# A change to a kernel

A Trainium2 kernel in Tile for eight cores. Each change is traced through the code before it is run; then its result is given, and at the end why.

## The inputs

From the reference program:

~~~python
D_MODEL = 1024
BATCH = 1
SEQ = 256
DEPTH = 1
MLA_HEADS = 8
MLA_Q_LORA = 384
MLA_KV_LORA = 256
MLA_DN = 64
MLA_DR = 32
MLA_DV = 64
ROPE_THETA = 10000.0
Q_BLOCK = 128
SSM_HEADS = 16
SSM_HEAD_DIM = 64
SSM_D_INNER = SSM_HEADS * SSM_HEAD_DIM
SSM_GROUPS = 4
SSM_STATE = 64
SSM_CONV = 5
SSM_CHUNK = 128
SSM_CONV_DIM = SSM_D_INNER + 2 * SSM_GROUPS * SSM_STATE
CNV_CH = 512
CNV_WIDTH = 31
N_EXPERTS = 32
TOP_K = 4
D_FF = 1024
SWIGLU_LIMIT = 7.0
SWIGLU_ALPHA = 1.702
MOE_BLOCK = 128
DN_ALPHA = (2 * DEPTH) ** 0.25
DN_BETA = (8 * DEPTH) ** -0.25
IN_SIZES = (MLA_Q_LORA, MLA_KV_LORA, MLA_DR,
            SSM_D_INNER, SSM_CONV_DIM, 2 * SSM_HEADS,
            CNV_CH, CNV_CH,
            3 * D_MODEL)
N_IN = sum(IN_SIZES)
kernel_name = "hybrid_mla_ssd_conformer_moe_deepnorm"
~~~

## The kernel

This version passes the check below. Parts that the changes do not touch are left out, as marked.

~~~python
import ml_dtypes
import numpy as np
import concourse.bass as bass
from concourse import mybir
BF = mybir.dt.bfloat16
F32 = mybir.dt.float32
H = mybir.dt.float16
I32 = mybir.dt.int32
ALU = mybir.AluOpType
ACT = mybir.ActivationFunctionType
AX = mybir.AxisListType
EIGHT = ("core_a", "core_b", "hbm")
GROUPS = [list(range(8))]
ALPHA = 2.0 ** 0.25
C = 96
def input_shard_spec():
    s = EIGHT
    return {
        "mla_q_norm": (None, s), "mla_kv_norm": (None, s),
        "mla_w_uq": (None, None, s), "mla_w_ukv": (None, None, s),
        "w_br_attn": (None, None, s), "w_br_ssm": (None, None, s), "w_br_conv": (None, None, s),
        "ssm_dt_bias": (None, None, s), "ssm_a_log": (None, None, s), "ssm_d": (None, s), "ssm_norm": (None, s),
        "cnv_dw_w": (None, None, s), "cnv_dw_b": (None, s), "cnv_ln_g": (None, s), "cnv_ln_b": (None, s),
        "b_br_conv": (None, s), "w_out": (None, None, s),
        "moe_w_gate_up": (None, s, None, None), "moe_b_gate_up": (None, s, None),
        "moe_w_down": (None, s, None, None), "moe_b_down": (None, s, None),
    }
# ... lines 28 to 43 left out
def kernel(tc, ins, outs):
    nc = tc.nc
    v, sc, gp, pe, sy = nc.vector, nc.scalar, nc.gpsimd, nc.tensor, nc.sync
    cb_np, cf_np = _consts()
    cb_d, cf_d = nc.inline_tensor(cb_np, name="kconsts_b"), nc.inline_tensor(cf_np, name="kconsts_f")
    pid_g = gp.partition_id()
# ... lines 50 to 52 left out
    def mm(out, l, r, first, last):
        return pe.matmul(out, lhsT=l, rhs=r, start=first, stop=last)
    def gather(out, src):
        with tc.collective(replica_groups=GROUPS, shared_outs=[out[:]], sems=1) as cc:
            (r,) = cc.sems
            inc = cc.remote_dma_broadcast_einops(out[:], src[:], remote_sem=r, repeat="R p f -> S p R f")
            cc.wait_inc(r, inc, acquire=[out[:]])
    def payload(pool, n, name, tag=""):
        snd = pool.tile([128, n], I32, name=name + "s")
        rcv = pool.tile([128, 8, n], I32, name=name + "r", tag=tag or name + "r")
        return snd, rcv
    wp = tc.alloc_tile_pool(name="wp", bufs=2)
    cp = tc.alloc_tile_pool(name="cp", bufs=1)
    pp = tc.alloc_tile_pool(name="pp", bufs=8, space=bass.MemoryType.PSUM)
    psum = [pp]
    def ps(shape, dt=F32, name="ps", tag="ps"):
        return psum[-1].tile(shape, dt, name=name, tag=tag)
    def warm(n, l, r, after=None):
        o = ps([128, 512], name="warm")
        for _ in range(n):
            w = mm(o[:], l, r, True, True)
            if after is not None:
                tc.add_manual_dep(w.ins, after.ins.name,
                                  mybir.DependencyInfo(mybir.DependencyClass.Sync, mybir.DependencyReason.DATA), reason="clock")
    wgu, wdn = {}, {}
    def expert_tiles(e, pool):
        wgu[e] = pool.tile([128, 8, 2048], BF, name=f"wgu{e}", tag="wgu")
        wdn[e] = pool.tile([128, 8, 1024], BF, name=f"wdn{e}", tag="wdn")
    stream = []
    def paced(dst, src):
        d = sy.dma_start(out=dst, in_=src)
        shape = dst.shape
        size, run = 2, 2 * shape[-1]
        for n in shape:
            size *= n
        cost = size / (330e3 if run >= 512 else 180e3)
        k, tot = len(stream) - 1, 0.0
        while k >= 0 and tot < 2.7:
            tot += stream[k][1]
            k -= 1
        if k >= 0:
            tc.add_manual_dep(d.ins, stream[k][0].ins.name,
                              mybir.DependencyInfo(mybir.DependencyClass.Sync, mybir.DependencyReason.DATA),
                              reason="load stream depth")
        stream.append((d, cost))
    def load_gu(e, m, cuts=(0, 512, 1024)):
        src = ins["moe_w_gate_up"][0, e].rearrange("(k p) (n c) -> n p k c", p=128, n=2)
        dst = wgu[e][:].rearrange("p k (n c) -> n p k c", n=2)
        for lo, hi_, m_ in zip(cuts, cuts[1:], m):
            for k in range(0, 8, m_):
                for n in range(2):
                    paced(dst[n, :, k:k + m_, lo:hi_], src[n, :, k:k + m_, lo:hi_])
                    if later and m_ > 1:
                        row(*later.pop(0), sy)
    def load_dn(e, m=1, cols=(0, 1024)):
        src = ins["moe_w_down"][0, e].rearrange("(k p) c -> p k c", p=128)
        for lo, hi_ in zip(cols, cols[1:]):
            ks = list(range(0, 9, m)) if lo < 768 else [0, 4, 6, 8]
            for k, k1 in zip(ks, ks[1:]):
                paced(wdn[e][:, k:k1, lo:hi_], src[:, k:k1, lo:hi_])
    cb = cp.tile([128, 896], BF, name="cb")
    cf = cp.tile([128, 128], F32, name="cf")
    identb, triu, iota, triu_s, tril, negu, negl = (cb[:, 128 * q:128 * q + 128] for q in range(7))
    iota = iota[:, 0:C]
    onesb = cp.tile([128, 128], BF, name="onesb")
    half = cp.tile([128, 16], F32, name="half")
    eps5 = cp.tile([128, 1], F32, name="eps5")
    lnb = cp.tile([128, 3, 128], F32, name="lnb")
    vrd = cp.tile([16, 128], BF, name="vrd")
    x1own = cp.tile([128, 2, 128], F32, name="x1own")
    g4w = cp.tile([128, 8, 76], I32, name="g4w")
    g4x = cp.tile([128, 8, 128], I32, name="g4x")
    g4 = g4x[:].bitcast(BF)
    cst = cp.tile([128, 2, 32], F32, name="cst")
    gbc = cp.tile([128, 16], F32, name="gbc")
    bgc = cp.tile([128, 64], F32, name="bgc")
    bgr = cp.tile([64, 128], BF, name="bgr")
    yb0 = cp.tile([C + 4, 1024], BF, name="yb0")
    identh = cp.tile([128, 128], H, name="identh")
    pb = tc.alloc_tile_pool(name="pb", bufs=1, side="right")
    p1 = tc.alloc_tile_pool(name="p1", bufs=1)
    def T(shape, dt, name, tag=""):
        return p1.tile(shape, dt, name=name, tag=tag or name)
    def B(shape, dt, name, tag=""):
        return pb.tile(shape, dt, name=name, tag=tag or name)
# ... lines 138 to 144 left out
    vrc = B([128, 128], BF, "vrc")
    for q in (vra[:], vrx[:], vrw[:], vrb[:], vrc[:]):
        gp.memset(q, 0.0)
    grp_g = pid_g // 2
    def row(dst, src, eng=None):
        (eng or gp).dma_start(out=dst, in_=src)
    sy.dma_start(out=xsb[:, 0, :], in_=xv[:, 0, :])
    sc.dma_start(out=cb[:, 0:128], in_=cb_d[:, 0:128])
    sc.dma_start(out=xsb[:, 1, :], in_=xv[:, 1, :])
    pid = sy.partition_id()
# ... lines 155 to 168 left out
    sc.dma_start(out=cb[:, 128:384], in_=cb_d[:, 128:384])
# ... lines 170 to 213 left out
    for j in range(3):
        paced(wg[:, :, j, :], win[:, :, bass.ds(pid * 128 + 4288 + 1024 * j, 128)])
    wo = B([128, 8, 128], BF, "wo")
    paced(wo[:], ins["w_out"][0].rearrange("(r p) f -> p r f", p=128))
# ... lines 218 to 223 left out
    paced(rwb[:], ins["router_w"][0].rearrange("(p r) e -> p r e", r=8))
    row(gbb[:, 0, :], ins["ln1_g"][0].rearrange("(p r) -> p r", r=8), sy)
    row(gbb[:, 1, :], ins["ln1_b"][0].rearrange("(p r) -> p r", r=8), sy)
    rwo = B([128, 32], BF, "rwo")
    paced(rwo[:], ins["router_w"][0][bass.ds(pid * 128, 128), :])
    later = [(vrc[4:5, :], ins["ln1_g"][0:1, bass.ds(pid * 128, 128)]),
             (vrc[5:6, :], ins["ln1_b"][0:1, bass.ds(pid * 128, 128)]),
             (vrc[6:7, :], ins["ln2_g"][0:1, bass.ds(pid * 128, 128)]),
             (vrc[8:9, 0:32], ins["router_b"][0:1, :]),
             (vrd[0:8, :], ins["ln1_g"][0].rearrange("(r p) -> r p", p=128)),
             (vrd[8:16, :], ins["ln1_b"][0].rearrange("(r p) -> r p", p=128)),
             (bgr[:], ins["moe_b_gate_up"][0].rearrange("e (c p) -> (e c) p", p=128)),
             (yb0[C:C + 4, :], ins["moe_b_down"][0])]
    for e in range(2):
        expert_tiles(e, wp)
        load_gu(e, (2 - e, 1 + e))
        load_dn(e, 1 + e)
    def bcast(out, vr_, r, c0, n, first, last):
        return mm(out, identb[:, r:r + 1].to_broadcast([128, 128]), vr_[:, c0:c0 + n], first, last)
    def colbias(out, vr_, r, c0, m, n, first, last, unit=None):
        return mm(out, vr_[:, c0:c0 + m], (identb if unit is None else unit[:])[:, r:r + 1].to_broadcast([128, n]), first, last)
    order1 = tc.manual_schedule(engines={mybir.EngineType.PE, mybir.EngineType.DVE, mybir.EngineType.Activation})
    order1.__enter__()
    dum = T([128, 512], BF, "dum")
    v.memset(dum[:], 0.0)
    v.memset(onesb[:], 1.0)
    v.memset(half[:], -0.5)
    v.memset(eps5[:], 1e-5)
    v.memset(wc[:, :, 48:64], 0.0)
    pay0w, cew = payload(p1, 132, "pay0")
    pay0, ce = pay0w[:].bitcast(H), cew[:].bitcast(H)
    us = T([128, 288], H, "us")
    v.memset(pay0w[96:128, 0:128], 0)
    v.memset(us[:], 0.0)
    ubc, uxs = (T([128, 260], H, name) for name in ("ubc", "uxs"))
    for u in (ubc, uxs):
        v.memset(u[:, 0:2], 0.0)
        v.memset(u[:, 258:260], 0.0)
    warm(3, dum[:, 0:128], dum[:])
    xT = T([128, 8, 256], BF, "xT")
    px = [ps([128, 2, 256], BF, name="px") for _ in range(4)]
    for t in range(2):
        for k in range(8):
            pe.transpose(out=px[k // 2][:, k % 2, t * 128:(t + 1) * 128], in_=xsb[:, t, k * 128:(k + 1) * 128], identity=identb)
    for q in range(4):
        if q % 2 == 0:
            v.tensor_copy(out=xT[:, 2 * q:2 * q + 2, :], in_=px[q][:])
        else:
            sc.copy(out=xT[:, 2 * q:2 * q + 2, :], in_=px[q][:])
    v.tensor_copy(out=identh[:], in_=identb)
    ii = T([128, 64], BF, "ii")
    v.tensor_copy(out=ii[0:64, :], in_=identb[0:64, 0:64])
    v.tensor_copy(out=ii[64:128, :], in_=identb[64:128, 64:128])
    idhalf = T([128, 16], BF, "idhalf")
    v.tensor_scalar(out=idhalf[:], in0=identb[:, 0:16], scalar1=0.5, scalar2=None, op0=ALU.mult)
    def proj(w, m=128, last=True):
        o = ps([128, 256])
        for k in range(8):
            mm(o[0:m, :], w(k), xT[:, k, :], k == 0, last and k == 7)
        return o
    def rstd(dst, src, mul, eps):
        n = dst.shape[1]
        v.tensor_scalar(out=dst, in0=src, scalar1=mul, scalar2=eps, op0=ALU.mult, op1=ALU.add)
        return gp.tensor_tensor(out=dst, in0=dst, in1=half[:, 0:n], op=ALU.pow)
    csq = T([96, 256], BF, "csq")
    pc = proj(lambda k: wc[:, k, :], 96)
    pva = ps([128, 128], BF)
    pe.transpose(out=pva[:], in_=vra[:], identity=identb)
    va = T([128, 2], F32, "va")
    v.tensor_copy(out=va[:], in_=pva[:, 0:2])
    sc.activation(out=csq[:], in_=pc[0:96, :], func=ACT.Square, bias=va[0:96, 0:1])
    v.tensor_scalar(out=pay0[0:96, 0:256], in0=pc[0:96, :], scalar1=va[0:96, 0:1], scalar2=va[0:96, 1:2],
                    op0=ALU.add, op1=ALU.mult)
    warm(2, dum[:, 0:128], dum[:])
    wds = T([128, 8, 36], BF, "wds")
    v.tensor_copy(out=wds[:, :, 0:32], in_=wdk[:, :, 0:32])
    v.tensor_copy(out=wds[:, :, 32:36].rearrange("p k (d h) -> p k d h", d=2),
                   in_=wdk[:, :, 32:64].rearrange("p k (d h) -> p k d h", d=2)[:, :, :, bass.ds(pid_v * 2, 2)])
    pay0f = pay0w[:, 128:132].bitcast(F32).rearrange("p (t c) -> p c t", t=2)
    pst = [ps([128, 2]) for _ in range(2)]
    for c, (lo, n) in enumerate(((0, 48), (64, 32))):
        for t in range(2):
            mm(pst[c][:, t:t + 1], csq[lo:lo + n, t * 128:(t + 1) * 128], onesb[lo:lo + n, 0:1], True, True)
        v.tensor_copy(out=pay0f[:, c, :], in_=pst[c][:])
    gather(cew, pay0w)
    pb_ = ps([128, 10])
    bcast(pb_[:], vrx, 3, 0, 10, True, True)
    pk = ps([128, 2, 36])
    for t in range(2):
        for k in range(8):
            mm(pk[:, t, :], xT[:, k, t * 128:(t + 1) * 128], wds[:, k, :], k == 0, False)
        bcast(pk[:, t, :], vrx, 2, 0, 36, False, True)
    warm(3, dum[:, 0:128], dum[:])
    pvw = ps([128, 128], BF)
    pe.transpose(out=pvw[:], in_=vrw[:], identity=identb)
    dtb = T([128, 10], F32, "dtb")
    v.tensor_copy(out=dtb[:], in_=pb_[:])
    nA = T([128, 4], F32, "nA")
    sc.activation(out=nA[:], in_=dtb[:, 4:8], func=ACT.Exp)
    kd = T([128, 2, 36], F32, "kd")
    v.tensor_copy(out=kd[:], in_=pk[:])
    dt0 = T([128, 2, 4], F32, "dt0")
    v.tensor_tensor(out=dt0[:], in0=kd[:, :, 32:36], in1=dtb[:, 0:4].unsqueeze(1).to_broadcast([128, 2, 4]), op=ALU.add)
    dneg = T([128, 2, 4], F32, "dneg")
    v.scalar_tensor_tensor(out=dneg[:], in0=dt0[:], scalar=-1.0, in1=dt0[:], op0=ALU.mult, op1=ALU.min)
    sc.activation(out=dneg[:], in_=dneg[:], func=ACT.Exp)
    sc.activation(out=dneg[:], in_=dneg[:], func=ACT.Ln, bias=1.0)
# ... lines 331 to 341 left out
    sc.activation(out=ldt[:], in_=dt[:], func=ACT.Ln)
    sc.preload_act_table_set("exp_and_others")
    abc = T([128, 2, 4, 128], H, "abc")
    gp.tensor_copy(out=abc[:].rearrange("p a b c -> p (a b) c"),
                   in_=av[:].rearrange("p a b -> p (a b)").unsqueeze(2).to_broadcast([128, 8, 128]))
    gp.tensor_copy(out=xown[:], in_=xsb[:, :, bass.ds(pid_g * 128, 128)])
    gp.tensor_copy(out=xoT[:], in_=xT[:, bass.ds(pid_g, 1), :].rearrange("p a b -> p (a b)"))
# ... lines 349 to 358 left out
    th = p1.tile([128, 256], F32, name="th", tag="slt", bufs=2)
    sc.activation(out=th[:], in_=pg[:], func=ACT.Tanh, bias=vw[:, 18:19], scale=0.5)
    qk = T([128, 4, 96], H, "qk")
    cosb = cf[:, 0:64].rearrange("p (t c) -> p t c", t=2)
    sinb = cf[:, 64:128].rearrange("p (t c) -> p t c", t=2)
    def rope(dst, src, name):
        ra = T([128, 2, 32], F32, "ra" + name)
        rb = T([128, 2, 32], F32, "rb" + name)
        v.tensor_tensor(out=ra[:], in0=src, in1=cosb, op=ALU.mult)
        v.tensor_tensor(out=rb[:, :, 0:16], in0=src[:, :, 16:32], in1=sinb[:, :, 0:16], op=ALU.mult)
        v.tensor_tensor(out=rb[:, :, 16:32], in0=src[:, :, 0:16], in1=sinb[:, :, 16:32], op=ALU.mult)
        v.tensor_tensor(out=dst, in0=ra[:], in1=rb[:], op=ALU.add)
    pq = ps([128, 2, 224], name="pq")
    for t in range(2):
        for r in range(8):
            mm(pq[:, t, :], ce[0:96, r, t * 128:(t + 1) * 128], wqk[0:96, r, :], r == 0, r == 7)
    v.tensor_tensor(out=triu_s, in0=triu, in1=identb, op=ALU.subtract)
    v.tensor_scalar(out=negu, in0=triu, scalar1=1e30, scalar2=-1e30, op0=ALU.mult, op1=ALU.add)
    v.tensor_scalar(out=tril, in0=triu_s, scalar1=-1.0, scalar2=1.0, op0=ALU.mult, op1=ALU.add)
    v.tensor_scalar(out=negl, in0=triu_s, scalar1=-1e30, scalar2=None, op0=ALU.mult)
    st = T([128, 4], F32, "st")
    v.tensor_reduce(out=st[:], in_=cew[:, :, 128:132].bitcast(F32).rearrange("p r c -> p c r"), axis=AX.X, op=ALU.add)
    stv = st[:].rearrange("p (t c) -> p c t", t=2)
    rr_ = T([128, 2, 2], F32, "rr")
    v.tensor_scalar(out=rr_[:, 0, :], in0=stv[:, 0, :], scalar1=0.25, scalar2=96e-6, op0=ALU.mult, op1=ALU.add)
    v.tensor_scalar(out=rr_[:, 1, :], in0=stv[:, 1, :], scalar1=1.0 / 256, scalar2=1e-6, op0=ALU.mult, op1=ALU.add)
    rrf = rr_[:].rearrange("p a b -> p (a b)")
    gp.tensor_tensor(out=rrf, in0=rrf, in1=half[:, 0:4], op=ALU.pow)
    rq, rkv = rr_[:, 0, :], rr_[:, 1, :]
    rope(qk[:, 2:4, 64:96], kd[:, :, 0:32], "k")
    v.scalar_tensor_tensor(out=us[0:64, 15:271], in0=th[0:64, :], scalar=1.0, in1=pa[0:64, :], op0=ALU.add, op1=ALU.mult)
    v.scalar_tensor_tensor(out=us[64:128, 14:270], in0=th[64:128, :], scalar=1.0, in1=pa[64:128, :], op0=ALU.add, op1=ALU.mult)
    sc.copy(out=qk[:, 0:2, 0:64], in_=pq[:, :, 0:64])
    rope(qk[:, 0:2, 64:96], pq[:, :, 64:96], "q")
    pvt = ps([128, 128], BF)
    pe.transpose(out=pvt[:], in_=vrb[:], identity=identb)
    vc = T([128, 24], F32, "vc")
    v.tensor_copy(out=vc[:], in_=pvt[:, 0:24])
# ... lines 397 to 401 left out
    for eng, lo in ((gp, 0), (v, 5)):
# ... lines 403 to 408 left out
    def pre_conv(w, brow, u):
        o = proj(w)
        sc.activation(out=u[:, 2:258], in_=o[:], func=ACT.Identity, bias=vc[:, brow:brow + 1])
        return u
# ... lines 413 to 440 left out
    E = T([128, 2, 2, 384], F32, "E", tag="tga")
# ... lines 442 to 454 left out
        return gp.tensor_tensor(out=blk[:, 0:5:4], in0=blk[:, 0:5:4], in1=blk[:, 2:6:3], op=ALU.add)
# ... lines 456 to 473 left out
    def soft(t):
        tt = slice(t, t + 1)
        sc.activation(out=pr[:, t, :], in_=psc[t][:], func=ACT.Exp, bias=nmx[:, tt], scale=rq[:, tt], accum_out=sm[:, tt])
    soft(0)
    tbc = T([64, 2, 256], F32, "tbc", tag="d")
    sc.activation(out=tbc[:], in_=pbc[:], func=ACT.Tanh)
# ... lines 480 to 490 left out
    tc.add_manual_dep(decays(1).ins, rc_i.ins.name,
# ... lines 492 to 500 left out
    M = T([128, 2, 2, 256], BF, "M", tag="c")
# ... lines 502 to 507 left out
    txs = p1.tile([128, 256], F32, name="txs", tag="slt", bufs=2)
    sc.activation(out=txs[:], in_=pxs[:], func=ACT.Tanh)
# ... lines 510 to 513 left out
    tz = p1.tile([128, 256], F32, name="tz", tag="slt", bufs=2)
    sc.activation(out=tz[:], in_=pz[:], func=ACT.Tanh, scale=0.5)
# ... lines 516 to 519 left out
    ct = p1.tile([128, 256], F32, name="ct", tag="ct")
    ch = T([128, 256], F32, "ch")
    putv = put[hi].rearrange("p a b -> p (a b)")
    sc.activation(out=ct[hi], in_=putv, func=ACT.Tanh, scale=vh[hi, 10:11], bias=vh[hi, 11:12])
# ... lines 524 to 527 left out
    sc.copy(out=xst[:], in_=pxt[:])
# ... lines 529 to 546 left out
    sc.copy(out=pay1h[0:64, :], in_=pO[:])
# ... lines 548 to 551 left out
    sc.activation(out=ysq[:], in_=y1[:], func=ACT.Square)
# ... lines 553 to 564 left out
        sc.activation(out=gt[:, t, :, :].rearrange("p a b -> p (a b)"), in_=pgt[:], func=ACT.Tanh, scale=0.5)
    order1.__exit__(None, None, None)
    p1.release()
    w3 = tc.alloc_tile_pool(name="w3", bufs=1, reuse_waits="tile")
# ... lines 569 to 573 left out
    with tc.collective(replica_groups=GROUPS, shared_outs=[g1w[:], g1h[:]], sems=2) as cc:
        r1, r2 = cc.sems
        i1 = cc.remote_dma_broadcast_einops(g1w[:], pay1w[:], remote_sem=r1, repeat="R p f -> S p R f")
        i2 = cc.remote_dma_broadcast_einops(g1h[:], pay1h[:], remote_sem=r2, repeat="R p f -> S p R f")
        cc.wait_inc(r1, i1, acquire=[g1w[:]])
        rsum = B([128, 4, 2], F32, "rsum")
        g1s = g1w[:, :, 128:130].bitcast(F32)
        v.tensor_tensor(out=rsum[:], in0=g1s[:, 0:8:2, :], in1=g1s[:, 1:8:2, :], op=ALU.add)
        rs = B([128, 8], F32, "rs")
        rstd(rs[:], rsum[:].rearrange("p a b -> p (a b)"), 1.0 / 256, 4e-6)
        cc.wait_inc(r2, i2, acquire=[g1h[:]])
    pA = ps([128, 2, 128], name="pA")
    pC = ps([128, 2, 128], name="pC")
# ... lines 587 to 606 left out
        sc.activation(out=ms1[:, g, :], in_=pS[1][:, g, :], func=ACT.Copy, scale=rs[:, 2 * g + 1:2 * g + 2])
# ... lines 608 to 619 left out
    for t in range(2):
        pe.transpose(out=pmt[:, t * 128:(t + 1) * 128], in_=mb[:, t, :], identity=identh[:])
    pay2 = B([128, 256], H, "pay2")
    v.tensor_scalar(out=pay2[:], in0=pmt[:], scalar1=0.5, scalar2=None, op0=ALU.mult)
    g2 = B([128, 8, 256], H, "g2", tag="f")
    gather(g2, pay2)
    plb = ps([128, 512])
    for j in range(3):
        bcast(plb[:, 128 * j:128 * j + 128], vrc, 4 + j, 0, 128, True, True)
    sc.copy(out=lnb[:].rearrange("p a b -> p (a b)"), in_=plb[:, 0:384])
    pgb = ps([128, 144], BF)
    pe.transpose(out=pgb[:, 0:16], in_=vrd[0:16, :], identity=identb[0:16, 0:16])
    pe.transpose(out=pgb[:, 16:144], in_=vrc[:], identity=identb)
    v.tensor_copy(out=gbc[:], in_=pgb[:, 0:16])
    pbg = ps([128, 64], BF)
    pe.transpose(out=pbg[:], in_=bgr[:], identity=identb[0:64, 0:64])
    v.tensor_copy(out=bgc[:], in_=pbg[:])
    gown = B([128, 1], F32, "gown")
# ... lines 638 to 641 left out
    for q in range(2):
        for r in range(8):
            mm(pcs[:, q, :], gbb[:, q, r:r + 1].to_broadcast([128, 128]), rwb[:, r, :], r == 0, q == 0 and r == 7)
    bcast(pcs[:, 1, :], vrc, 8, 0, 32, False, True)
    v.tensor_copy(out=cst[:], in_=pcs[:])
    warm(7, identb, wbs[:, 0:4, :].rearrange("p a b -> p (a b)"))
    pmT = ps([128, 256], name="pmT")
    for r in range(8):
        mm(pmT[:], wo[:, r, :], g2[:, r, :], r == 0, r == 7)
    pm = ps([128, 2, 128], name="pm")
    for t in range(2):
        for r in range(8):
            mm(pm[:, t, :], g2[:, r, t * 128:(t + 1) * 128], wo[:, r, :], r == 0, r == 7)
    rT = B([128, 256], F32, "rT")
    v.scalar_tensor_tensor(out=rT[:], in0=xoT[:], scalar=ALPHA, in1=pmT[:], op0=ALU.mult, op1=ALU.add)
    rx = x1own
    v.scalar_tensor_tensor(out=rx[:], in0=xown[:], scalar=ALPHA, in1=pm[:], op0=ALU.mult, op1=ALU.add)
    plg = ps([128, 2, 32])
    for t in range(2):
        mm(plg[:, t, :], rT[:, t * 128:(t + 1) * 128], gwo[:], True, True)
    warm(10, identb, wbs[:, 0:4, :].rearrange("p a b -> p (a b)"))
    sc.copy(out=pay4x[:].bitcast(BF), in_=rx[:].rearrange("p a b -> p (a b)"))
    for t in range(2):
        v.bn_stats(out=pay4w[:, 64 + 6 * t:70 + 6 * t].bitcast(F32), in_=rx[:, t, :])
    v.tensor_copy(out=pay4w[:, 0:64].bitcast(F32), in_=plg[:].rearrange("p a b -> p (a b)"))
    with tc.collective(replica_groups=GROUPS, shared_outs=[g4w[:], g4x[:]], sems=2) as cc:
        r1, r2 = cc.sems
        i1 = cc.remote_dma_broadcast_einops(g4w[:], pay4w[:], remote_sem=r1, repeat="R p f -> S p R f")
        i2 = cc.remote_dma_broadcast_einops(g4x[:], pay4x[:], remote_sem=r2, repeat="R p f -> S p R f")
        cc.wait_inc(r1, i1, acquire=[g4w[:]])
        cc.wait_inc(r2, i2, acquire=[g4x[:]])
    order2.__exit__(None, None, None)
    order3 = tc.manual_schedule(engines={mybir.EngineType.PE, mybir.EngineType.DVE, mybir.EngineType.Activation, mybir.EngineType.SP})
# ... lines 675 to 679 left out
    p2 = tc.alloc_tile_pool(name="p2", bufs=1, side="right", reuse_waits="tile")
    T = lambda shape, dt, name, tag="": p2.tile(shape, dt, name=name, tag=tag or name)
    gb2 = T([128, 2, 1024], BF, "gb2")
    for q, name in enumerate(("ln2_g", "ln2_b")):
        paced(gb2[:, q, :], ins[name][0:1, :].to_broadcast([128, 1024]))
    g1st = g4w[:, :, 64:76].bitcast(F32)
    mu = T([128, 2, 2], F32, "mu1")
    ag = [v.bn_aggr(out=mu[:, t, :], in_=g1st[:, :, 6 * t:6 * t + 6]) for t in range(2)]
    warm(7, identb, cb[:, 0:512], ag[0])
    s1 = T([128, 2], F32, "s1")
    sc.activation(out=s1[:], in_=mu[:, :, 1], func=ACT.Sqrt, bias=eps5[:])
    lg = T([128, 2, 32], F32, "lg")
    v.tensor_reduce(out=lg[:].rearrange("p a b -> p (a b)"), in_=g4w[:, :, 0:64].bitcast(F32).rearrange("p r c -> p c r"),
                    axis=AX.X, op=ALU.add)
    nmu = T([128, 2, 2], F32, "nmu")
    v.tensor_scalar(out=nmu[:, 0, :], in0=mu[:, :, 0], scalar1=-1.0, scalar2=None, op0=ALU.mult)
    v.reciprocal(out=s1[:], in_=s1[:])
    v.tensor_tensor(out=nmu[:, 1, :], in0=nmu[:, 0, :], in1=s1[:], op=ALU.mult)
    for t in range(2):
        v.scalar_tensor_tensor(out=lg[:, t, :], in0=cst[:, 0, :], scalar=nmu[:, 0, t:t + 1], in1=lg[:, t, :], op0=ALU.mult, op1=ALU.add)
    for t in range(2):
        v.scalar_tensor_tensor(out=lg[:, t, :], in0=lg[:, t, :], scalar=s1[:, t:t + 1], in1=cst[:, 1, :], op0=ALU.mult, op1=ALU.add)
    x1n = T([128, 8, 2, 128], H, "x1n", tag="big0")
    sc.activation(out=x1n[:, :, 0, :], in_=g4[:, :, 0:128], func=ACT.Identity, scale=s1[:, 0:1], bias=nmu[:, 1, 0:1])
    sc.activation(out=x1n[:, :, 1, :], in_=g4[:, :, 128:256], func=ACT.Identity, scale=s1[:, 1:2], bias=nmu[:, 1, 1:2])
    m8 = T([128, 2, 8], F32, "m8")
    maskb = T([128, 2, 4], BF, "maskb")
    own = lg[:, :, bass.ds(pid_v * 4, 4)]
    for t in range(2):
        v.max(out=m8[:, t, :], in_=lg[:, t, :])
    v.tensor_tensor(out=maskb[:], in0=own, in1=m8[:, :, 3:4].to_broadcast([128, 2, 4]), op=ALU.is_ge)
    ppos = ps([128, 2, 4])
    mm(ppos[:, 0, :], triu_s, maskb[:, 0, :], True, True)
# ... lines 713 to 715 left out
    for t in range(2):
        mm(pct[:], onesb[:], maskb[:, t, :], t == 0, t == 1)
    warm(3, g4[:, 0, 0:128], g4[:, 1:3, 0:256])
    pos = T([128, 2, 4], F32, "pos")
    v.scalar_tensor_tensor(out=pos[:], in0=ppos[:], scalar=1.0, in1=maskb[:], op0=ALU.add, op1=ALU.mult)
    hb = tc.alloc_tile_pool(name="hb", bufs=2, side="right")
    def one_hot(es, r):
        n, e = len(es), es[0]
        S = hb.tile([128, 2, n, C], H, name=f"S{n}", tag=f"S{n}", bufs=2 if n > 1 else 1)
        for t in range(2):
            if r == 0:
                v.tensor_tensor(out=S[:, t], in0=iota.unsqueeze(1).to_broadcast([128, n, C]),
                                in1=pos[:, t, e:e + n].unsqueeze(2).to_broadcast([128, n, C]), op=ALU.is_equal)
            else:
                v.tensor_scalar(out=S[:, t, 0], in0=iota, scalar1=float(r * C), scalar2=pos[:, t, e:e + 1], op0=ALU.add, op1=ALU.is_equal)
        return S
    def gather_tokens(S, r):
        n = S.shape[2]
        xg = hb.tile([128, 8, n, C], H, name="xg", bufs=2) if r == 0 else T([128, 8, n, C], H, "xg1", tag="g5")
        for k in range(8):
            o = ps([128, n, C], name="oxg")
            for t in range(2):
                mm(o[:].rearrange("p a b -> p (a b)"), x1n[:, k, t, :], S[:, t].rearrange("p a b -> p (a b)"), t == 0, t == 1)
            if k % 2 == 0:
                v.tensor_scalar(out=xg[:, k], in0=o[:], scalar1=gbc[:, k:k + 1], scalar2=gbc[:, 8 + k:9 + k], op0=ALU.mult, op1=ALU.add)
            else:
                sc.activation(out=xg[:, k], in_=o[:], func=ACT.Identity, scale=gbc[:, k:k + 1], bias=gbc[:, 8 + k:9 + k])
        return [xg[:, :, i, :] for i in range(n)]
    def gated(e, S, i, bias=False):
        n = C + 4 if bias else C
        SG = hb.tile([128, 2, n], H, name=f"SG{n}", bufs=1 if bias else 3)
        for t in range(2):
            gp.tensor_scalar(out=SG[:, t, 0:C], in0=S[:, t, i], scalar1=Gh[:, t, e:e + 1], scalar2=None, op0=ALU.mult)
        if bias:
            gp.tensor_copy(out=SG[:, :, C:n], in_=G[:])
        return SG
    def turned(SG, r):
        n = SG.shape[2]
        g_ = hb.tile([n, 256], H, name=f"GT{n}{r > 0}", bufs=1 if r or n > C else 3)
        og = ps([n, 256], H, name="og")
        for t in range(2):
            pe.transpose(out=og[:, t * 128:(t + 1) * 128], in_=SG[:, t], identity=identh[:])
        sc.copy(out=g_[:], in_=og[:])
        return g_
    def up_tiles():
        return [hb.tile([128, 4, C], BF, name=n) for n in ("g_", "u_", "t_")]
# ... lines 762 to 764 left out
        def project():
            pgu[:] = [ps([128, w, C], name="pgu") for _ in range(2)]
            for i in range(2):
                for j in range(w):
                    c0 = 1024 * i + 128 * (j0 + j)
                    for k in range(8):
                        mm(pgu[i][:, j, :], wgu_[:, k, c0:c0 + 128], xg[:, k, :], k == 0, k == 7)
        def gate():
            for j in range(w):
                c = 16 * e + j0 + j
                v.tensor_scalar(out=g_[:, j, :], in0=pgu[0][:, j, :], scalar1=bgc[:, c:c + 1], scalar2=7.0, op0=ALU.add, op1=ALU.min)
        def act():
            sc.activation(out=t_, in_=g_, func=ACT.Tanh, scale=0.851)
            for j in range(w):
                c = 16 * e + j0 + j
                sc.activation(out=u_[:, j, :], in_=pgu[1][:, j, :], func=ACT.Identity, bias=bgc[:, c + 8:c + 9])
        def product():
            v.tensor_scalar(out=u_, in0=u_, scalar1=7.0, scalar2=-7.0, op0=ALU.min, op1=ALU.max)
            v.scalar_tensor_tensor(out=u_, in0=u_, scalar=1.0, in1=g_, op0=ALU.add, op1=ALU.mult)
            v.scalar_tensor_tensor(out=h_[:, j0:j0 + w, :], in0=t_, scalar=1.0, in1=u_, op0=ALU.add, op1=ALU.mult)
        return project, gate, act, product
    def up(e, q, xg, wgu_, h_):
        for step in up_steps(e, 4 * q, 4, xg, wgu_, h_):
            step()
    def down(yb, h_, wdn_):
        py = [ps([C, 512], name="py") for _ in range(2)]
        for j in range(8):
            for n in range(2):
                mm(py[n][:], h_[:, j, :], wdn_[:, j, n * 512:(n + 1) * 512], j == 0, j == 7)
        v.tensor_copy(out=yb[0:C, 0:512], in_=py[0][:])
        sc.copy(out=yb[0:C, 512:1024], in_=py[1][:])
        return yb
    def hidden():
        return hb.tile([128, 8, C], BF, name="h_")
    S01 = one_hot((0, 1), 0)
    XG = gather_tokens(S01, 0)
# ... lines 801 to 805 left out
    G = T([128, 2, 4], F32, "G")
    Gh = T([128, 2, 4], F32, "Gh")
    ovf = T([128, 2, 1024], BF, "ovf", tag="big1")
    gp.tensor_scalar(out=nm0[:], in0=m8[:, :, 0], scalar1=-1.0, scalar2=None, op0=ALU.mult)
    v.tensor_copy(out=ow[:], in_=own)
    sc.preload_act_table_set("exp_and_others")
    for t in range(2):
        sc.activation(out=e4[:, t, :], in_=m8[:, t, 0:4], func=ACT.Exp, bias=nm0[:, t:t + 1], accum_out=se[:, t:t + 1])
        sc.activation(out=G[:, t, :], in_=ow[:, t, :], func=ACT.Exp, bias=nm0[:, t:t + 1])
    cnt = T([128, 5], F32, "cnt")
    v.tensor_copy(out=cnt[:, 0:4], in_=pct[:])
    v.tensor_reduce(out=cnt[:, 4:5], in_=cnt[:, 0:4], axis=AX.X, op=ALU.max)
    cmi = T([128, 5], I32, "cmi")
    v.tensor_copy(out=cmi[:], in_=cnt[:])
    hs = [hidden() for _ in range(2)]
    up(0, 0, XG[0], wgu[0], hs[0])
    XG += gather_tokens(S23, 0)
    v.reciprocal(out=se[:], in_=se[:])
    for t in range(2):
        v.scalar_tensor_tensor(out=G[:, t, :], in0=G[:, t, :], scalar=se[:, t:t + 1], in1=maskb[:, t, :], op0=ALU.mult, op1=ALU.mult)
    v.tensor_scalar(out=Gh[:], in0=G[:], scalar1=0.5, scalar2=None, op0=ALU.mult)
    SGs = [gated(e, S01 if e < 2 else S23, e % 2, e == 0) for e in range(4)]
    for t in range(2):
        gp.tensor_scalar(out=x1own[:, t, :], in0=x1own[:, t, :], scalar1=mu[:, t, 0:1], scalar2=s1[:, t:t + 1], op0=ALU.subtract, op1=ALU.mult)
    gp.tensor_tensor(out=x1own[:], in0=x1own[:], in1=lnb[:, 0, :].unsqueeze(1).to_broadcast([128, 2, 128]), op=ALU.mult)
    x1a = T([128, 2, 128], H, "x1a")
    gp.tensor_tensor(out=x1own[:], in0=x1own[:], in1=lnb[:, 1, :].unsqueeze(1).to_broadcast([128, 2, 128]), op=ALU.add)
    gp.tensor_scalar(out=x1a[:], in0=x1own[:], scalar1=ALPHA, scalar2=None, op0=ALU.mult)
    up(0, 1, XG[0], wgu[0], hs[0])
    up(1, 0, XG[1], wgu[1], hs[1])
    ybs = [down(yb0, hs[0], wdn[0])]
    hs.append(hidden())
    up(1, 1, XG[1], wgu[1], hs[1])
    GTs = [turned(SGs[e], 0) for e in range(4)]
    for _ in range(2):
        warm(1, identb, cb[:, 0:512])
    up(2, 0, XG[2], wgu[2], hs[2])
    most = nc.values_load(cmi[0:1, 4:5], min_val=0, max_val=256)
    def yb_tile(r=0):
        return hb.tile([C, 1024], BF, name="yb", tag=f"yb{r > 0}", bufs=1 if r else 3)
# ... lines 846 to 848 left out
    psum.append(tc.alloc_tile_pool(name="pp2", bufs=4, space=bass.MemoryType.PSUM, reuse_waits="tile"))
    oc = [[ps([128, 512], name="oc", tag="oc") for n in range(2)] for t in range(2)]
    def combine(e, first, last):
        for n in range(2):
            for t in range(2):
                if e < 0:
                    mm(oc[t][n][:], identb, ovf[:, t, n * 512:(n + 1) * 512], first, last)
                else:
                    mm(oc[t][n][:], GTs[e][:, t * 128:(t + 1) * 128], ybs[e][:, n * 512:(n + 1) * 512], first, last)
# ... lines 858 to 860 left out
    with tc.If(most > C):
        gp.memset(ovf[:], 0.0)
        def overflow(e, r):
            S1 = one_hot([e], r)
            (xg,) = gather_tokens(S1, r)
            GT = turned(gated(e, S1, 0), r)
            h4 = hb.tile([128, 8, C], BF, name="h4", bufs=1)
# ... lines 868 to 876 left out
        for e in (1, 2, 3, 0):
            more = nc.values_load(cmi[0:1, e:e + 1], min_val=0, max_val=256)
            with tc.If(more > C):
                if e == 0:
                    for k in range(8):
# ... lines 882 to 887 left out
    t2 = up_tiles()
    qs = [up_steps(3, 0, 4, XG[3], wgu[3], hs[3])] + [up_steps(3, j0, 2, XG[3], wgu[3], hs[3], t2) for j0 in (4, 6)]
    for q, step in ((0, 0), (0, 1), (0, 2), (1, 0), (1, 1), (0, 3), (1, 2), (2, 0), (2, 1), (1, 3), (2, 2), (2, 3)):
        qs[q][step]()
    yb3 = yb_tile()
    ybs.append(yb3)
    pay5 = T([128, 2, 8, 128], BF, "pay5", tag="big0")
    py3 = [ps([C, 512], name="py"), ps([C, 256], name="py"), ps([C, 256], name="py")]
    def down3(o, lo, hi_, js):
        for j in js:
            mm(o[:], hs[3][:, j, :], wdn[3][:, j, lo:hi_], j == 0, j == 7)
    def combine3(lo, hi_):
        for t in range(2):
            pe.matmul(oc[t][lo // 512][:, lo % 512:lo % 512 + hi_ - lo], lhsT=GTs[3][:, t * 128:(t + 1) * 128], rhs=yb3[:, lo:hi_],
                      start=False, stop=True, skip_group_check=lo == 768)
        for t in range(2):
            dst = pay5[:, t, lo // 128:hi_ // 128, :]
            ov = oc[t][lo // 512][:, lo % 512:lo % 512 + hi_ - lo].rearrange("p (a b) -> p a b", b=128)
            if t == 0:
                sc.copy(out=dst, in_=ov)
            else:
                v.tensor_copy(out=dst, in_=ov)
    down3(py3[0], 0, 512, range(4))
    combine(2, False, False)
    down3(py3[0], 0, 512, range(4, 8))
    sc.copy(out=yb3[:, 0:512], in_=py3[0][:])
    down3(py3[1], 512, 768, range(8))
    v.tensor_copy(out=yb3[:, 512:768], in_=py3[1][:])
    combine3(0, 512)
    down3(py3[2], 768, 1024, range(4))
    combine3(512, 768)
    down3(py3[2], 768, 1024, range(4, 8))
    sc.copy(out=yb3[:, 768:1024], in_=py3[2][:])
    combine3(768, 1024)
    sc.preload_act_table_set("sqrt_and_others")
    warm(6, identb, gb2[:, 0, 0:512])
    g5 = T([128, 2, 8, 128], BF, "g5")
    payn = T([128, 2, 6], F32, "payn")
    payr = T([128, 2, 128], H, "payr")
    gn = T([128, 2, 8, 6], F32, "gn")
    of = T([128, 2, 8, 128], H, "of", tag="big1")
    ds = T([128, 2, 2, 128], H, "ds")
    m2 = T([128, 2, 2], F32, "m2")
    s2 = T([128, 2], F32, "s2")
    nm2 = T([128, 2], F32, "nm2")
    pr5 = [ps([128, 128], name="pr5") for _ in range(2)]
    for t in range(2):
        mm(pr5[t][:], identh[:], x1a[:, t, :], True, False)
    with tc.collective(replica_groups=GROUPS, shared_outs=[g5[:], gn[:], of[:]], sems=6) as cc:
        for t in range(2):
            inc = cc.remote_dma_broadcast_einops(g5[:, t], pay5[:, t], remote_sem=cc.sems[t], rearrange="R P S F -> S P R F")
        for t in range(2):
            cc.wait_inc(cc.sems[t], inc, acquire=[g5[:, t]])
            for r in range(8):
                mm(pr5[t][:], identb, g5[:, t, r, :], False, r == 7)
            v.bn_stats(out=payn[:, t, :], in_=pr5[t][:])
            v.tensor_tensor(out=payr[:, t, :], in0=pr5[t][:], in1=lnb[:, 2, :], op=ALU.mult)
            for q, (dst, src) in enumerate(((gn, payn), (of, payr))):
                cc.remote_dma_broadcast_einops(dst[:, t], src[:, t, :], remote_sem=cc.sems[2 + 2 * t + q], repeat="R p f -> S p R f")
        po = [[ps([128, 512], name="po", tag="oc") for n in range(2)] for t in range(2)]
        for t in range(2):
            for n in range(2):
                mm(po[t][n][:], identb, gb2[:, 1, 512 * n:512 * n + 512], True, False)
        warm(2, identb, gb2[:, 0, 0:512])
        for t in range(2):
            tt = slice(t, t + 1)
            cc.wait_inc(cc.sems[2 + 2 * t], inc, acquire=[gn[:, t]])
            v.bn_aggr(out=m2[:, t, :], in_=gn[:, t])
            v.tensor_scalar(out=nm2[:, tt], in0=m2[:, t, 0:1], scalar1=-1.0, scalar2=None, op0=ALU.mult)
            sc.activation(out=s2[:, tt], in_=m2[:, t, 1:2], func=ACT.Sqrt, bias=eps5[:])
            v.reciprocal(out=s2[:, tt], in_=s2[:, tt])
            sc.activation(out=ds[:, t, 1, :], in_=identh[:], func=ACT.Copy, scale=s2[:, tt])
            v.tensor_scalar(out=ds[:, t, 0, :], in0=identh[:], scalar1=s2[:, tt], scalar2=nm2[:, tt], op0=ALU.mult, op1=ALU.mult)
        for t in range(2):
            cc.wait_inc(cc.sems[3 + 2 * t], inc, acquire=[of[:, t]])
    outb = T([128, 2, 1024], BF, "outb", tag="big0")
    ov = outs[0][0].rearrange("(t p) d -> t p d", p=128)
    for t in range(2):
        for n in range(2):
            mm(po[t][n][:], ds[:, t, 0, :], gb2[:, 0, 512 * n:512 * n + 512], False, False)
        for n in range(2):
            mm(po[t][n][:], ds[:, t, 1, :], of[:, t, 4 * n:4 * n + 4, :].rearrange("p a b -> p (a b)"), False, True)
        v.tensor_copy(out=outb[:, t, 0:512], in_=po[t][0][:])
        sc.copy(out=outb[:, t, 512:1024], in_=po[t][1][:])
    for t in range(2):
        for n in range(2):
            (sc if t and n else sy).dma_start(out=ov[t][:, 512 * n:512 * n + 512], in_=outb[:, t, 512 * n:512 * n + 512])
    order3.__exit__(None, None, None)
    for p in (hb, p2, w3, psum[-1], cp, wp):
        p.release()
~~~

## The check

Each version is built for the chip and then run in the instruction-level simulator with its race detector on. The run must end, and the outputs must be finite and agree with the reference within bounds. A version can fail by a data race, a semaphore race, a deadlock, NaN or inf, wrong values, a read of memory that it has not written, or a refusal by the build. The simulator fills memory that was never written with NaN and refuses most reads of bytes that still belong to an earlier tile. Tile gives a tile its slot at its first write; tiles of one tag take their slots in the order in which the code first writes them, while other ready work may be reordered; a deadlock over slots is found when the kernel is built.

## Change 1, to the kernel above

~~~diff
--- before.py
+++ after.py
@@ -119,7 +119,6 @@
     eps5 = cp.tile([128, 1], F32, name="eps5")
     lnb = cp.tile([128, 3, 128], F32, name="lnb")
     vrd = cp.tile([16, 128], BF, name="vrd")
-    x1own = cp.tile([128, 2, 128], F32, name="x1own")
     g4w = cp.tile([128, 8, 76], I32, name="g4w")
     g4x = cp.tile([128, 8, 128], I32, name="g4x")
     g4 = g4x[:].bitcast(BF)
@@ -227,8 +226,9 @@
     rwo = B([128, 32], BF, "rwo")
     paced(rwo[:], ins["router_w"][0][bass.ds(pid * 128, 128), :])
     later = [(vrc[4:5, :], ins["ln1_g"][0:1, bass.ds(pid * 128, 128)]),
-             (vrc[5:6, :], ins["ln1_b"][0:1, bass.ds(pid * 128, 128)]),
-             (vrc[6:7, :], ins["ln2_g"][0:1, bass.ds(pid * 128, 128)]),
+             *((vrc[5 + j:6 + j, :].rearrange("o (n c) -> o n c", n=2),
+                ins[name][0:1, :].rearrange("o (n c) -> o n c", n=2)[:, :, bass.ds(pid * 64, 64)])
+               for j, name in enumerate(("ln1_g", "ln1_b", "ln2_g"))),
              (vrc[8:9, 0:32], ins["router_b"][0:1, :]),
              (vrd[0:8, :], ins["ln1_g"][0].rearrange("(r p) -> r p", p=128)),
              (vrd[8:16, :], ins["ln1_b"][0].rearrange("(r p) -> r p", p=128)),
@@ -250,10 +250,9 @@
     v.memset(half[:], -0.5)
     v.memset(eps5[:], 1e-5)
     v.memset(wc[:, :, 48:64], 0.0)
-    pay0w, cew = payload(p1, 132, "pay0")
-    pay0, ce = pay0w[:].bitcast(H), cew[:].bitcast(H)
+    pay0, ce = T([96, 256], H, "pay0"), T([96, 8, 256], H, "ce")
+    pay0s, ces = T([128, 4], F32, "pay0s"), T([128, 8, 4], F32, "ces")
     us = T([128, 288], H, "us")
-    v.memset(pay0w[96:128, 0:128], 0)
     v.memset(us[:], 0.0)
     ubc, uxs = (T([128, 260], H, name) for name in ("ubc", "uxs"))
     for u in (ubc, uxs):
@@ -292,20 +291,25 @@
     va = T([128, 2], F32, "va")
     v.tensor_copy(out=va[:], in_=pva[:, 0:2])
     sc.activation(out=csq[:], in_=pc[0:96, :], func=ACT.Square, bias=va[0:96, 0:1])
-    v.tensor_scalar(out=pay0[0:96, 0:256], in0=pc[0:96, :], scalar1=va[0:96, 0:1], scalar2=va[0:96, 1:2],
+    v.tensor_scalar(out=pay0[:], in0=pc[0:96, :], scalar1=va[0:96, 0:1], scalar2=va[0:96, 1:2],
                     op0=ALU.add, op1=ALU.mult)
     warm(2, dum[:, 0:128], dum[:])
     wds = T([128, 8, 36], BF, "wds")
     v.tensor_copy(out=wds[:, :, 0:32], in_=wdk[:, :, 0:32])
     v.tensor_copy(out=wds[:, :, 32:36].rearrange("p k (d h) -> p k d h", d=2),
                    in_=wdk[:, :, 32:64].rearrange("p k (d h) -> p k d h", d=2)[:, :, :, bass.ds(pid_v * 2, 2)])
-    pay0f = pay0w[:, 128:132].bitcast(F32).rearrange("p (t c) -> p c t", t=2)
+    pay0f = pay0s[:].rearrange("p (t c) -> p c t", t=2)
     pst = [ps([128, 2]) for _ in range(2)]
     for c, (lo, n) in enumerate(((0, 48), (64, 32))):
         for t in range(2):
             mm(pst[c][:, t:t + 1], csq[lo:lo + n, t * 128:(t + 1) * 128], onesb[lo:lo + n, 0:1], True, True)
         v.tensor_copy(out=pay0f[:, c, :], in_=pst[c][:])
-    gather(cew, pay0w)
+    with tc.collective(replica_groups=GROUPS, shared_outs=[ce[:], ces[:]], sems=2) as cc:
+        r1, r2 = cc.sems
+        inc = cc.remote_dma_broadcast_einops(ce[:], pay0[:], remote_sem=r1, repeat="R p f -> S p R f")
+        cc.remote_dma_broadcast_einops(ces[:], pay0s[:], remote_sem=r2, repeat="R p f -> S p R f")
+        cc.wait_inc(r1, inc, acquire=[ce[:]])
+        cc.wait_inc(r2, inc, acquire=[ces[:]])
     pb_ = ps([128, 10])
     bcast(pb_[:], vrx, 3, 0, 10, True, True)
     pk = ps([128, 2, 36])
@@ -377,7 +381,7 @@
     v.tensor_scalar(out=tril, in0=triu_s, scalar1=-1.0, scalar2=1.0, op0=ALU.mult, op1=ALU.add)
     v.tensor_scalar(out=negl, in0=triu_s, scalar1=-1e30, scalar2=None, op0=ALU.mult)
     st = T([128, 4], F32, "st")
-    v.tensor_reduce(out=st[:], in_=cew[:, :, 128:132].bitcast(F32).rearrange("p r c -> p c r"), axis=AX.X, op=ALU.add)
+    v.tensor_reduce(out=st[:], in_=ces[:].rearrange("p r c -> p c r"), axis=AX.X, op=ALU.add)
     stv = st[:].rearrange("p (t c) -> p c t", t=2)
     rr_ = T([128, 2, 2], F32, "rr")
     v.tensor_scalar(out=rr_[:, 0, :], in0=stv[:, 0, :], scalar1=0.25, scalar2=96e-6, op0=ALU.mult, op1=ALU.add)
@@ -625,8 +629,9 @@
     gather(g2, pay2)
     plb = ps([128, 512])
     for j in range(3):
-        bcast(plb[:, 128 * j:128 * j + 128], vrc, 4 + j, 0, 128, True, True)
-    sc.copy(out=lnb[:].rearrange("p a b -> p (a b)"), in_=plb[:, 0:384])
+        bcast(plb[:, 128 * j:128 * j + 128], vrc, 5 + j, 0, 128, True, True)
+    sc.activation(out=lnb[:, 0:2, :].rearrange("p a b -> p (a b)"), in_=plb[:, 0:256], func=ACT.Copy, scale=ALPHA)
+    sc.copy(out=lnb[:, 2, :], in_=plb[:, 256:384])
     pgb = ps([128, 144], BF)
     pe.transpose(out=pgb[:, 0:16], in_=vrd[0:16, :], identity=identb[0:16, 0:16])
     pe.transpose(out=pgb[:, 16:144], in_=vrc[:], identity=identb)
@@ -654,7 +659,7 @@
             mm(pm[:, t, :], g2[:, r, t * 128:(t + 1) * 128], wo[:, r, :], r == 0, r == 7)
     rT = B([128, 256], F32, "rT")
     v.scalar_tensor_tensor(out=rT[:], in0=xoT[:], scalar=ALPHA, in1=pmT[:], op0=ALU.mult, op1=ALU.add)
-    rx = x1own
+    rx = B([128, 2, 128], F32, "rx")
     v.scalar_tensor_tensor(out=rx[:], in0=xown[:], scalar=ALPHA, in1=pm[:], op0=ALU.mult, op1=ALU.add)
     plg = ps([128, 2, 32])
     for t in range(2):
@@ -699,9 +704,9 @@
         v.scalar_tensor_tensor(out=lg[:, t, :], in0=cst[:, 0, :], scalar=nmu[:, 0, t:t + 1], in1=lg[:, t, :], op0=ALU.mult, op1=ALU.add)
     for t in range(2):
         v.scalar_tensor_tensor(out=lg[:, t, :], in0=lg[:, t, :], scalar=s1[:, t:t + 1], in1=cst[:, 1, :], op0=ALU.mult, op1=ALU.add)
-    x1n = T([128, 8, 2, 128], H, "x1n", tag="big0")
-    sc.activation(out=x1n[:, :, 0, :], in_=g4[:, :, 0:128], func=ACT.Identity, scale=s1[:, 0:1], bias=nmu[:, 1, 0:1])
-    sc.activation(out=x1n[:, :, 1, :], in_=g4[:, :, 128:256], func=ACT.Identity, scale=s1[:, 1:2], bias=nmu[:, 1, 1:2])
+    x1n = T([128, 2, 8, 128], H, "x1n", tag="big0")
+    sc.activation(out=x1n[:, 0], in_=g4[:, :, 0:128], func=ACT.Identity, scale=s1[:, 0:1], bias=nmu[:, 1, 0:1])
+    sc.activation(out=x1n[:, 1], in_=g4[:, :, 128:256], func=ACT.Identity, scale=s1[:, 1:2], bias=nmu[:, 1, 1:2])
     m8 = T([128, 2, 8], F32, "m8")
     maskb = T([128, 2, 4], BF, "maskb")
     own = lg[:, :, bass.ds(pid_v * 4, 4)]
@@ -735,7 +740,7 @@
         for k in range(8):
             o = ps([128, n, C], name="oxg")
             for t in range(2):
-                mm(o[:].rearrange("p a b -> p (a b)"), x1n[:, k, t, :], S[:, t].rearrange("p a b -> p (a b)"), t == 0, t == 1)
+                mm(o[:].rearrange("p a b -> p (a b)"), x1n[:, t, k, :], S[:, t].rearrange("p a b -> p (a b)"), t == 0, t == 1)
             if k % 2 == 0:
                 v.tensor_scalar(out=xg[:, k], in0=o[:], scalar1=gbc[:, k:k + 1], scalar2=gbc[:, 8 + k:9 + k], op0=ALU.mult, op1=ALU.add)
             else:
@@ -825,12 +830,11 @@
         v.scalar_tensor_tensor(out=G[:, t, :], in0=G[:, t, :], scalar=se[:, t:t + 1], in1=maskb[:, t, :], op0=ALU.mult, op1=ALU.mult)
     v.tensor_scalar(out=Gh[:], in0=G[:], scalar1=0.5, scalar2=None, op0=ALU.mult)
     SGs = [gated(e, S01 if e < 2 else S23, e % 2, e == 0) for e in range(4)]
-    for t in range(2):
-        gp.tensor_scalar(out=x1own[:, t, :], in0=x1own[:, t, :], scalar1=mu[:, t, 0:1], scalar2=s1[:, t:t + 1], op0=ALU.subtract, op1=ALU.mult)
-    gp.tensor_tensor(out=x1own[:], in0=x1own[:], in1=lnb[:, 0, :].unsqueeze(1).to_broadcast([128, 2, 128]), op=ALU.mult)
-    x1a = T([128, 2, 128], H, "x1a")
-    gp.tensor_tensor(out=x1own[:], in0=x1own[:], in1=lnb[:, 1, :].unsqueeze(1).to_broadcast([128, 2, 128]), op=ALU.add)
-    gp.tensor_scalar(out=x1a[:], in0=x1own[:], scalar1=ALPHA, scalar2=None, op0=ALU.mult)
+    x1a = T([128, 2, 2, 64], H, "x1a")
+    own1 = x1n[:].rearrange("p t k c -> p t (k c)").rearrange("p t (n c) -> p n t c", n=2)
+    gp.tensor_copy(out=x1a[:], in_=own1[:, :, :, bass.ds(pid_g * 64, 64)])
+    for j, op in enumerate((ALU.mult, ALU.add)):
+        gp.tensor_tensor(out=x1a[:], in0=x1a[:], in1=lnb[:, j, :].rearrange("p (n c) -> p n c", n=2).unsqueeze(2).to_broadcast([128, 2, 2, 64]), op=op)
     up(0, 1, XG[0], wgu[0], hs[0])
     up(1, 0, XG[1], wgu[1], hs[1])
     ybs = [down(yb0, hs[0], wdn[0])]
@@ -891,7 +895,8 @@
         qs[q][step]()
     yb3 = yb_tile()
     ybs.append(yb3)
-    pay5 = T([128, 2, 8, 128], BF, "pay5", tag="big0")
+    pay5t = T([128, 2048], BF, "pay5", tag="big0")
+    pay5 = [pay5t[:, 0:1024].rearrange("p (s t c) -> p s t c", s=8, t=2), pay5t[:, 1024:2048].rearrange("p (t s c) -> p t s c", t=2, s=8)]
     py3 = [ps([C, 512], name="py"), ps([C, 256], name="py"), ps([C, 256], name="py")]
     def down3(o, lo, hi_, js):
         for j in js:
@@ -901,15 +906,14 @@
             pe.matmul(oc[t][lo // 512][:, lo % 512:lo % 512 + hi_ - lo], lhsT=GTs[3][:, t * 128:(t + 1) * 128], rhs=yb3[:, lo:hi_],
                       start=False, stop=True, skip_group_check=lo == 768)
         for t in range(2):
-            dst = pay5[:, t, lo // 128:hi_ // 128, :]
-            ov = oc[t][lo // 512][:, lo % 512:lo % 512 + hi_ - lo].rearrange("p (a b) -> p a b", b=128)
+            dst = pay5[1][:, t, (lo - 512) // 64:(hi_ - 512) // 64, :] if lo else pay5[0][:, :, t, :]
+            ov = oc[t][lo // 512][:, lo % 512:lo % 512 + hi_ - lo].rearrange("p (a b) -> p a b", b=64)
             if t == 0:
                 sc.copy(out=dst, in_=ov)
             else:
                 v.tensor_copy(out=dst, in_=ov)
-    down3(py3[0], 0, 512, range(4))
     combine(2, False, False)
-    down3(py3[0], 0, 512, range(4, 8))
+    down3(py3[0], 0, 512, range(8))
     sc.copy(out=yb3[:, 0:512], in_=py3[0][:])
     down3(py3[1], 512, 768, range(8))
     v.tensor_copy(out=yb3[:, 512:768], in_=py3[1][:])
@@ -921,7 +925,7 @@
     combine3(768, 1024)
     sc.preload_act_table_set("sqrt_and_others")
     warm(6, identb, gb2[:, 0, 0:512])
-    g5 = T([128, 2, 8, 128], BF, "g5")
+    g5 = [T([128, 8, 2, 64], BF, "g5a", tag="g5"), T([128, 2, 8, 64], BF, "g5b")]
     payn = T([128, 2, 6], F32, "payn")
     payr = T([128, 2, 128], H, "payr")
     gn = T([128, 2, 8, 6], F32, "gn")
@@ -932,14 +936,20 @@
     nm2 = T([128, 2], F32, "nm2")
     pr5 = [ps([128, 128], name="pr5") for _ in range(2)]
     for t in range(2):
-        mm(pr5[t][:], identh[:], x1a[:, t, :], True, False)
-    with tc.collective(replica_groups=GROUPS, shared_outs=[g5[:], gn[:], of[:]], sems=6) as cc:
-        for t in range(2):
-            inc = cc.remote_dma_broadcast_einops(g5[:, t], pay5[:, t], remote_sem=cc.sems[t], rearrange="R P S F -> S P R F")
-        for t in range(2):
-            cc.wait_inc(cc.sems[t], inc, acquire=[g5[:, t]])
+        mm(pr5[t][:], identh[:], x1a[:, :, t, :], True, False)
+    with tc.collective(replica_groups=GROUPS, shared_outs=[g5[0][:], g5[1][:], gn[:], of[:]], sems=7) as cc:
+        inc = cc.remote_dma_broadcast_einops(g5[0][:].rearrange("p r t c -> p r (t c)"), pay5[0].rearrange("p s t c -> p s (t c)"),
+                                             remote_sem=cc.sems[6], rearrange="R P S F -> S P R F")
+        for t in range(2):
+            cc.remote_dma_broadcast_einops(g5[1][:, t], pay5[1][:, t], remote_sem=cc.sems[t], rearrange="R P S F -> S P R F")
+        cc.wait_inc(cc.sems[6], inc, acquire=[g5[0][:]])
+        for t in range(2):
             for r in range(8):
-                mm(pr5[t][:], identb, g5[:, t, r, :], False, r == 7)
+                mm(pr5[t][:, 0:64], identb, g5[0][:, r, t, :], False, False)
+        for t in range(2):
+            cc.wait_inc(cc.sems[t], inc, acquire=[g5[1][:, t]])
+            for r in range(8):
+                mm(pr5[t][:, 64:128], identb, g5[1][:, t, r, :], False, r == 7)
             v.bn_stats(out=payn[:, t, :], in_=pr5[t][:])
             v.tensor_tensor(out=payr[:, t, :], in0=pr5[t][:], in1=lnb[:, 2, :], op=ALU.mult)
             for q, (dst, src) in enumerate(((gn, payn), (of, payr))):
@@ -966,7 +976,7 @@
         for n in range(2):
             mm(po[t][n][:], ds[:, t, 0, :], gb2[:, 0, 512 * n:512 * n + 512], False, False)
         for n in range(2):
-            mm(po[t][n][:], ds[:, t, 1, :], of[:, t, 4 * n:4 * n + 4, :].rearrange("p a b -> p (a b)"), False, True)
+            mm(po[t][n][:], ds[:, t, 1, :], of[:, t, :, 64 * n:64 * n + 64], False, True)
         v.tensor_copy(out=outb[:, t, 0:512], in_=po[t][0][:])
         sc.copy(out=outb[:, t, 512:1024], in_=po[t][1][:])
     for t in range(2):
~~~

### Trace

1. The hunks, in order.
- `x1own` (1 KiB per partition) leaves `cp`.
- `later` gains an entry: `vrc` rows 5, 6, 7 now hold two-halves slices of ln1_g, ln1_b, ln2_g. Row 4 stays.
- `pay0w`/`cew` become `pay0` [96,256], `ce` [96,8,256], `pay0s` [128,4], `ces` [128,8,4]. The memset of rows 96 to 127 goes.
- The first gather becomes a two-semaphore collective; `st` reads `ces`.
- `lnb` comes from rows 5 to 7, its first two parts scaled by ALPHA.
- `rx` becomes a `pb` tile.
- `x1n` changes layout to [p, t, k, c], and `gather_tokens` follows.
- `x1a` is formed from `x1n` on GpSimd.
- `pay5`, `g5`, the last collective (7 semaphores), the `pr5` matmuls and the `of` read use 64-column halves. `down3(py3[0])` is merged after `combine(2)`.

2. Are all `later` entries issued? The list is 1 + 3 + 5 = 9, previously 8. `load_gu` pops when `m_ > 1`. For e=0, `(2, 1)` gives k = 0, 2, 4, 6 times two n, so 8 pops. For e=1, `(1, 2)` gives up to 8 more, and the ninth (`yb0[C:C + 4, :]`) goes there. Both precede every printed reader. Shapes: destination [1,2,64]; source [1,2,512] sliced at `pid * 64`, for core 7 columns 448 to 511, inside 512. The row DMA is on `sy` and `pid` is `sy`'s register.

3. Do rows 5 to 7 collide with other rows? Row 8 is router_b, and the memset covers the rest. `gown` (partly left out) presumably wants ln1_g in the 128-slice, and row 4 still holds that. `bcast(..., vrc, 5 + j, ...)` for j = 0, 1, 2 selects rows 5, 6, 7. The `ACT.Copy` with `scale=ALPHA` reads PSUM and writes fp32 SBUF. All 384 columns of `lnb` are written.

4. Is every byte of the first payload written? `pay0[:]` is written whole from `pc[0:96, :]`, 96 partitions by 256. `pay0f` is `pay0s` as [p, c, t]; c = 0 and 1 each write two t, so 4 of 4 columns on 128 partitions, because each matmul has 128 stationary columns. Printed readers of `ce` use `ce[0:96, r, ...]`, inside the new tile. No printed line still names `cew` or `pay0w`.

5. Semaphores there: `inc` comes from the 96-partition send on `r1` and is reused for the 128-partition send on `r2`. Could the counts differ? The Trainium skill says a DMA's semaphore rises by 16 whatever number of engines carries data, and 96 and 128 partitions both give 16 engines. The kernel also reuses one `inc` from a 128x8x128 send for a 6-float one, so payload size does not enter. Each semaphore has one send and one wait. Whether the remote helper accepts 96 partitions is not printed; nothing printed forbids it.

6. Space: `cp` loses 1024 B and `pb` gains 1024 B while both live. The payload was 528 + 4224 B and is now 512 + 16 + 4096 + 128 B, the same 4752. Later `g5` was one 4096 B slot; now it is 2048 under tag "g5" (`xg1` is 1536 there) plus 2048 for "g5b". `big0` stays 4096. After `pb` is gone, 1 KiB is gained. `rx`'s printed readers, `pay4x` and `bn_stats`, lie in order2.

7. `x1n`: `x1n[:, 0]` is [128,8,128], matching `g4[:, :, 0:128]`. The matmul takes `x1n[:, t, k, :]`, the same 128 features for k. `own1` merges (k c) to 1024 features, splits them in two of 512 and slices 64 at `pid_g * 64`: features n*512 + pid*64 + c. The register is GpSimd's and the copy runs on GpSimd.

8. `x1a` value: copy, times ALPHA·g, plus ALPHA·b, hence ALPHA(x̂g + b), as before. `lnb[:, j, :]` becomes [128,2,1,64] broadcast to [128,2,2,64]: three free dims, all in SBUF, no PSUM operand. The in-place steps stay on the same partitions. Precision: the residual now comes from `pay4x`, which is bf16, instead of fp32 `rx`. That is a relative rounding of about 2^-9, the size of rounding `pay5` and `outb` already apply. No failure by values follows.

9. Does the added reader of `x1n` create a slot cycle? `pay5t` in `big0` waits for the GpSimd copy, whose inputs are `x1n` and a register. The two GpSimd operations after it need `lnb`, written in order2. None waits on `pay5t`, so the chain ends.

10. `pay5`: lo=0 writes `pay5[0][:, :, t, :]`, [128,8,64], from 512 columns. lo=512 writes s = 0..3 of `pay5[1]`, lo=768 writes s = 4..7. Each bytes range is written once before the sends. Destination s gets columns s*64 and 512 + s*64, the same features as step 7. `"p s t c -> p s (t c)"` merges strides 64 and 1, which is contiguous. The merged `down3` keeps j = 0..7 with start at 0 and stop at 7. `combine(2)` uses `ybs[2]` (its writer lies in left-out lines), required ahead of `py3[0]`'s evacuation before too, and it does not read `py3`.

11. Last collective: semaphore 6 for `g5[0]`, 0 and 1 for `g5[1]`, 2 to 5 for statistics and rows: seven, one send and one wait each. PE reads `g5[0]` after the wait on 6 and `g5[1][:, t]` after the wait on t. `g5a` may take over `xg1`'s slot, as `g5` did, and is listed in `shared_outs`.

12. `pr5` accumulation: the first matmul has start=True on all 128 columns with rhs `x1a[:, :, t, :]`, [128,2,64], 128 elements. A 2-D output with a 3-D moving operand already occurs in `warm(3, ..., g4[:, 1:3, 0:256])`. Then columns 0:64 add eight times without start, and 64:128 add eight times, with stop only at the last. By the Trainium skill's PSUM page the first matmul clears the bank's bits and sets those of its columns, so both halves add; stop has no hardware effect. `pr5[0]` and `pr5[1]` are separate tiles, hence separate banks, and no other start hits them meanwhile.

13. Would a group check object to columns 0:64 never having a stop? `combine3` gives a partial stop at lo=512 on `oc[t][1]`, whose group opened over 512 columns, and needs `skip_group_check` only for lo=768, after that stop. This fits a group kept per bank, open until any stop. In `pr5` the only stop is the last matmul, so no matmul follows a closed group. A check keyed on start address would instead dislike `[:, 64:128]`; the printed lines do not exclude it, so some risk remains.

14. Output: `of[:, t, :, 64 * n:64 * n + 64]` is [128,8,64] = 512 elements ordered (r, c), which is feature 512n + 64r + c, matching `gb2` columns 512n to 512n + 511. `payr` multiplies by `lnb[:, 2, :]`, ln2_g in the same (n, c) order. `bn_aggr` combines equal counts, whichever columns they are.

15. Weighing: layouts agree end to end, and every new tile is written before its read. The riskiest new access is the split accumulation in `pr5`, closed by the single full-width start and the stop at `r == 7`. The 96-partition send is second, resting on the unseen helper. The forecast is a pass.

Verdict before the run: it passes the check (chance of passing: 73 in 100).

### Result

The version passed the check.

## Why change 1 passed

A near version was refused by the build:

~~~text
ValueError: Not enough space for pool "hb" with 28.90625 kb per partition, max_allocated=0 in MemoryType.SB. There was 28.8125 kb per partition left
Pool allocated at kernel.py:801
~~~

From that version to this one:

~~~diff
--- before.py
+++ after.py
@@ -896,5 +896,6 @@
     yb3 = yb_tile()
     ybs.append(yb3)
-    pay5 = [T([128, 8, 2, 64], BF, "pay5a", tag="big0"), T([128, 2, 8, 64], BF, "pay5b")]
+    pay5t = T([128, 2048], BF, "pay5", tag="big0")
+    pay5 = [pay5t[:, 0:1024].rearrange("p (s t c) -> p s t c", s=8, t=2), pay5t[:, 1024:2048].rearrange("p (t s c) -> p t s c", t=2, s=8)]
     py3 = [ps([C, 512], name="py"), ps([C, 256], name="py"), ps([C, 256], name="py")]
     def down3(o, lo, hi_, js):
@@ -938,5 +939,5 @@
         mm(pr5[t][:], identh[:], x1a[:, :, t, :], True, False)
     with tc.collective(replica_groups=GROUPS, shared_outs=[g5[0][:], g5[1][:], gn[:], of[:]], sems=7) as cc:
-        inc = cc.remote_dma_broadcast_einops(g5[0][:].rearrange("p r t c -> p r (t c)"), pay5[0][:].rearrange("p s t c -> p s (t c)"),
+        inc = cc.remote_dma_broadcast_einops(g5[0][:].rearrange("p r t c -> p r (t c)"), pay5[0].rearrange("p s t c -> p s (t c)"),
                                              remote_sem=cc.sems[6], rearrange="R P S F -> S P R F")
         for t in range(2):
~~~

The margin that the refusal exposes is SBUF space in the last phase, and the line that keeps it is `pay5t = T([128, 2048], BF, "pay5", tag="big0")`. At 2 bytes an element it is 4096 B per partition. The same tag already holds `x1n`, [128, 2, 8, 128] in fp16, also 4096 B, so the two halves of `pay5` cost nothing. The rule of the pools, with which the message agrees, is that a tag's slot has the size of its largest tile and every new tag without `offset=` adds its own, `bufs` of them (one in `p2`).

The near version made `pay5a` (2048 B) under `big0` and `pay5b` (2048 B) under its own tag. `big0` stayed at 4096 B because of `x1n`, so `p2` grew by 2048 B. The message gives 28.90625 kb needed for `hb` against 28.8125 kb left: 96 B short. Returning 2048 B leaves 30.8125 kb, 1952 B to spare.

The other replacements balance: `g5` goes from 4096 B to 2048 + 2048 B, `x1a` stays 512 B, and `cp` loses the 1024 B of `x1own`. `rx` goes to `pb`, where the build found room.

The split sums also hold: `mm(pr5[t][:], identh[:], x1a[:, :, t, :], True, False)` opens all 128 columns once, and both halves add to it.

On a chip. No chip run of this version is shown, and a pass in the simulator leaves that open.

The trace in hindsight. The forecast was right. Step 6 decided it: `big0` "stays 4096" and the other sizes recount as equal, with 1024 B moved from `cp` to `pb`, though it never formed the total for `hb`. Step 5 reached equal counts through a local-DMA rule; for these pushes each sender adds 2 to every receiver, 16 in all, whatever the partition count. Step 13 guessed how the group check works; the pass shows only that it accepts `pr5`, with its single stop on columns 64:128. The pass also settles the doubt about a 96-partition send and the bf16 residual of step 8, in the simulator only. Steps 3 (`gown`) and 10 (writer of `ybs[2]`) rested on left-out lines.

To carry over. When a tile is split into separately sent halves, check the tag of each half: a half under a new tag (without `offset=`) adds its full size, times the tag's `bufs`, to the pool, while two views of one tile in an already large enough slot add nothing.
